# A change to a kernel

A Trainium2 kernel in Tile. Each change is traced through the code before it is run; then its result is given, and at the end why.

## The inputs

From the reference program:

~~~python
D_MODEL = 1024
BATCH = 1
SEQ = 1024
DEPTH = 1
DEC_BATCH = 1
DEC_SEQ = 64
PAST_LEN = 512
CHUNK = 64
QBLK = 128
D_MIX = D_MODEL
N_MIXERS = 4
G_WIDTH = D_MIX // N_MIXERS
HEAD_DIM = 64
N_HEADS = G_WIDTH // HEAD_DIM
CONV_W = 31
N_MEM = 256
MEM_HEADS = 4
MEM_HEAD_DIM = D_MODEL // MEM_HEADS
D_FF = 4 * D_MODEL
EPS = 1e-6
NEG_BIG = -1e30
SPLIT_SIZES = (G_WIDTH, G_WIDTH, G_WIDTH, G_WIDTH, G_WIDTH, N_HEADS, G_WIDTH, G_WIDTH, G_WIDTH, G_WIDTH, G_WIDTH, G_WIDTH, G_WIDTH)
P_IN = 12 * G_WIDTH + N_HEADS
kernel_name = 'hybrid_streaming_encoder_step'
_first_inputs = setup_inputs
_narrow_inputs = setup_inputs
~~~

The reference program's inputs, by name, type and shape:

~~~text
x_prompt: float32 [1, 1024, 1024]
x_sample: float32 [1, 64, 1024]
mem_prompt: float32 [1, 256, 1024]
cache_conv: float32 [1, 1, 30, 256]
cache_fox_k: float32 [1, 1, 512, 4, 64]
cache_fox_v: float32 [1, 1, 512, 4, 64]
cache_fox_logf: float32 [1, 1, 512, 4]
state_hgrn: float32 [1, 1, 4, 64, 64]
cache_sb_k: float32 [1, 1, 512, 4, 64]
cache_sb_v: float32 [1, 1, 512, 4, 64]
cache_mem_k: float32 [1, 1, 256, 4, 256]
cache_mem_v: float32 [1, 1, 256, 4, 256]
norm_mix: float32 [1, 1024]
w_in: float32 [1, 1024, 3076]
b_fox_f: float32 [1, 4]
conv_w: float32 [1, 31, 256]
conv_b: float32 [1, 256]
conv_ln_g: float32 [1, 256]
conv_ln_b: float32 [1, 256]
hgrn_lb: float32 [1, 256]
hgrn_norm: float32 [1, 64]
w_out: float32 [1, 1024, 1024]
norm_mem: float32 [1, 1024]
w_mq: float32 [1, 1024, 1024]
w_mk: float32 [1, 1024, 1024]
w_mv: float32 [1, 1024, 1024]
w_mo: float32 [1, 1024, 1024]
norm_ffn: float32 [1, 1024]
w_up: float32 [1, 1024, 4096]
w_down: float32 [1, 4096, 1024]
norm_final: float32 [1024]
~~~

## The kernel

This version passes the check below. Parts that the changes do not touch are left out, as marked.

~~~python
from contextlib import ExitStack
import concourse.bass as bass
import concourse.tile as tile
from concourse import mybir
from concourse._compat import with_exitstack
from concourse.masks import make_identity
F32 = mybir.dt.float32
F32R = mybir.dt.float32r
BF16 = mybir.dt.bfloat16
U8 = mybir.dt.uint8
AF = mybir.ActivationFunctionType
ALU = mybir.AluOpType
PSUM = bass.MemoryType.PSUM
DRAM = bass.MemoryType.DRAM
P = 128
D = 1024
KD = D // P
SP = 1024
SS = 64
T = SP + SS
# ... lines 21 to 23 left out
HD = 64
# ... lines 25 to 33 left out
PROJ_ORDER = "sb0 h0 sb1 ff cv fox0 h1 fox1 kv".split()
# ... lines 35 to 39 left out
def kernel_body(ctx: ExitStack, tc: tile.TileContext, *args):
    nc = tc.nc
    (x_prompt, x_sample, mem_prompt, cache_conv, cache_fox_k, cache_fox_v, cache_fox_logf,
     state_hgrn, cache_sb_k, cache_sb_v, cache_mem_k, cache_mem_v,
     norm_mix, w_in, b_fox_f, conv_w, conv_b, conv_ln_g, conv_ln_b, hgrn_lb, hgrn_norm,
     w_out, norm_mem, w_mq, w_mk, w_mv, w_mo, norm_ffn, w_up, w_down, norm_final) = args[:31]
# ... lines 46 to 49 left out
    w_in, w_out, w_mq, w_mk, w_mv, w_mo = w_in[0], w_out[0], w_mq[0], w_mk[0], w_mv[0], w_mo[0]
    w_up, w_down = w_up[0], w_down[0]
# ... lines 52 to 55 left out
    def act(out, in_, func, **kw):
        nc.scalar.activation(out=out, in_=in_, func=func, **kw)
    V, Q = nc.vector, nc.gpsimd
    nc.scalar.preload_act_table_set("natural_log_exp_and_others")
    const = ctx.enter_context(tc.tile_pool(name="const", bufs=1))
# ... lines 61 to 63 left out
    V.tensor_copy(out=ident_bf, in_=ident)
# ... lines 65 to 70 left out
    def causal(name, strict):
        m = const.tile([P, P], BF16, name=name)
        Q.memset(m, 0.0)
        Q.affine_select(out=m, in_=m, compare_op=ALU.is_ge, fill=NEG, base=-1 if strict else 0,
                        pattern=[[-1, P]], channel_multiplier=1)
        m2 = const.tile([P, SS], BF16, name=name + "2")
        Q.memset(m2, 0.0)
        for o in (0, 64):
            Q.affine_select(out=m2[o:o + 64], in_=m2[o:o + 64], compare_op=ALU.is_ge, fill=NEG,
# ... lines 80 to 85 left out
    for m in LEVELS[1:]:
        nb = 64 // m
        f = const.tile([P, nb], F32, name=f"lf{m}", tag="lvlf", bufs=1)
        Q.memset(f, 1.0)
        Q.affine_select(out=f, in_=f, compare_op=ALU.is_ge, fill=0.0, base=0,
                        pattern=[[-2 * m, nb]], channel_multiplier=1)
        Q.affine_select(out=f, in_=f, compare_op=ALU.is_ge, fill=0.0, base=m - 1,
                        pattern=[[2 * m, nb]], channel_multiplier=-1)
        u = const.tile([P, nb], U8, name=f"lu{m}")
        Q.tensor_copy(out=u, in_=f)
        lvl[m] = u
    def gain(src, name, queue=Q):
        t = const.tile([P, KD], F32, name=name)
        queue.dma_start(out=t, in_=src.rearrange("(k p) -> p k", p=P))
        return t
    g_mix = gain(norm_mix[0], "g_mix", nc.sync)
    g_mem = gain(norm_mem[0], "g_mem")
    g_ffn = gain(norm_ffn[0], "g_ffn")
    cvec = const.tile([P, 3, 2], F32, name="cvec")
    for j, v in enumerate((conv_b, conv_ln_g, conv_ln_b)):
        Q.dma_start(out=cvec[:, j, :], in_=v[0].rearrange("(k p) -> p k", p=P))
    hnorm = const.tile([P, 1], F32, name="hnorm")
    for o in (0, 64):
# ... lines 109 to 119 stand in the diff
        V.tensor_tensor(out=t, in0=y, in1=y, op=ALU.mult)
        V.scalar_tensor_tensor(out=t, in0=t, scalar=-0.5, in1=v, op0=ALU.mult, op1=ALU.mult)
        V.scalar_tensor_tensor(out=y, in0=t, scalar=1.5, in1=y, op0=ALU.add, op1=ALU.mult)
        return y
    def softplus_tail(out, z):
        act(out, z, AF.Abs)
        act(out, out, AF.Exp, scale=-1.0)
        act(out, out, AF.Ln, bias=1.0)
    def sigmoid(out, z):
        softplus_tail(out, z)
        V.scalar_tensor_tensor(out=out, in0=z, scalar=0.0, in1=out, op0=ALU.min, op1=ALU.subtract)
        act(out, out, AF.Exp)
    def split(hi, lo, src):
        act(hi, src, AF.Copy)
        V.tensor_tensor(out=lo, in0=src, in1=hi.bitcast(F32), op=ALU.subtract)
    wp = ctx.enter_context(tc.tile_pool(name="wp", bufs=2))
    early = {}
    def fetch_w(src, r0, kt, c0, cols=P):
        raw = wp.tile([P, KD, P], F32, name="wr", tag="wr")[:, :kt, :cols]
        nc.sync.dma_start(out=raw, in_=src[r0:r0 + kt * P, c0:c0 + cols].rearrange("(k p) c -> p k c", p=P))
        return raw
    def load_w(src, r0, kt, c0, dst=None):
        raw = early.pop(c0) if src is w_in and c0 in early else fetch_w(src, r0, kt, c0)
        hi, lo = dst or (wp.tile([P, KD, P], F32R, name=nm, tag=nm) for nm in ("wh", "wl"))
        split(hi[:, :kt], lo[:, :kt], raw)
        return hi, lo
    def mm3(ps, w, a, kt=KD, group=0):
        prio = tc.cur_priority
        for k in range(kt):
# ... lines 149 to 153 left out
            mm(ps, w[1][:, k], ah, False, k == kt - 1)
            if group and k % group == group - 1:
                tc.cur_priority = prio
    dram = ctx.enter_context(tc.tile_pool(name="dram", bufs=1, space=DRAM))
    xT_d = dram.tile([P, KD, T], F32, name="xT_d")
    pj_d = dram.tile([12, P, T], F32, name="pj_d")
    mkT_d = dram.tile([KD, P, NMEM], F32, name="mkT_d")
    mix_d = dram.tile([KD, P, T], F32, name="mix_d")
    x2_d = dram.tile([KD, P, T], F32, name="x2_d")
    hid_d = dram.tile([DFF // (2 * P), 7, P, 576], F32, name="hid_d")
    TT = [(i * P, P) for i in range(SP // P)] + [(SP, SS)]
    CH = [(0, 512), (512, 256), (768, 320)]
    GR = ((0, 512, [(0, 512)]), (512, 576, [(0, 320), (320, 256)]))
    pools = [ctx.enter_context(tc.tile_pool(name="ap", bufs=16))]
    mx = ExitStack()
    hx_ = mx.enter_context(tc.tile_pool(name="hx", bufs=16))
    def pair(which):
        return [pools[which].tile([P, 576], F32R, name="ap", tag="ap") for _ in range(2)]
    def pair0():
        return [hx_.tile([P, 512], F32R, name="hx", tag="hx") for _ in range(2)]
    hx = [[pair0() for _ in range(KD)], [pair(0) for _ in range(KD)]]
    def h_at(k, t0, n):
        g = 0 if t0 < 512 else 1
        t0 -= GR[g][0]
        return hx[g][k][0][:, t0:t0 + n], hx[g][k][1][:, t0:t0 + n]
    ps_mm = mx.enter_context(tc.tile_pool(name="ps_mm", bufs=2, space=PSUM))
    att = mx.enter_context(tc.tile_pool(name="att", bufs=2))
    wk = mx.enter_context(tc.tile_pool(name="wk", bufs=2))
    rb = wk.tile([P, T], F32, name="rb", tag="rb", bufs=1)
    with ExitStack() as pa:
        xa = pa.enter_context(tc.tile_pool(name="xa", bufs=1))
        ps_a = pa.enter_context(tc.tile_pool(name="ps_a", bufs=4, space=PSUM))
        ss = xa.tile([P, 9], F32, name="ss")
        V.memset(ss, 0.0)
        junk = att.tile([P, 2, D], BF16, name="junk", tag="vn")
        xt = []
        for i, (t0, n) in enumerate(TT):
            xt.append((att.tile([P, T], F32, name=f"xt{i}", tag=("vn", "qT")[i - 7])[:, :D] if i >= 7 else
                       xa.tile([P, D], F32, name=f"xt{i}")))
            nc.sync.dma_start(out=xt[i][:n], in_=x_prompt[t0:t0 + n] if i < 8 else x_sample)
            if i in (3, 6):
                c = (C_SK, C_SV)[i // 3 - 1]
                early[c] = fetch_w(w_in, 0, KD, c)
        def stats(c0, cn, tiles):
            for i in tiles:
                n = TT[i][1]
                if i % 2:
                    V.tensor_tensor_reduce(out=junk[:n, 1], in0=xt[i][:n], in1=xt[i][:n], scale=1.0, scalar=0.0,
                                           op0=ALU.mult, op1=ALU.add, accum_out=ss[:n, i:i + 1])
                else:
                    act(junk[:n, 0], xt[i][:n], AF.Square, accum_out=ss[:n, i:i + 1])
            r = rstd_chain(xa, len(tiles), ss[:, tiles[0]:tiles[0] + len(tiles)], "ra", scale=1.0 / D)
            pr = ps_a.tile([P, 512], F32, name="pr", tag="pr", bufs=1)
            for j, i in enumerate(tiles):
                n = TT[i][1]
                dg = xa.tile([P, P], F32, name="dg", tag="dg", bufs=2)
                V.tensor_scalar(out=dg[:n, :n], in0=ident[:n, :n], scalar1=r[:n, j:j + 1], scalar2=None, op0=ALU.mult)
                mm(pr[:, j * P:j * P + n], ones[:n], dg[:n, :n], True, True)
            act(rb[:, c0:c0 + cn], pr[:, :cn], AF.Copy)
        for c0, cn in CH:
            tiles = [i for i, (t0, n) in enumerate(TT) if c0 <= t0 < c0 + cn]
            for k in range(KD):
                px = ps_a.tile([P, 512], F32, name="px", tag="px")
                for i in tiles:
                    t0, n = TT[i]
                    nc.tensor.transpose(px[:, t0 - c0:t0 - c0 + n], xt[i][:n, k * P:(k + 1) * P], ident[:n, :n])
                hi, lo = h_at(k, c0, cn)
                act(hi, px[:, :cn], AF.Identity, scale=g_mix[:, k:k + 1])
                V.scalar_tensor_tensor(out=lo, in0=px[:, :cn], scalar=g_mix[:, k:k + 1], in1=hi.bitcast(F32),
                                       op0=ALU.mult, op1=ALU.subtract)
                xs = xa.tile([P, 512], F32, name="xs", tag="xs", bufs=4)
                if k % 2:
                    V.tensor_copy(out=xs[:, :cn], in_=px[:, :cn])
                else:
                    act(xs[:, :cn], px[:, :cn], AF.Copy)
                nc.sync.dma_start(out=xT_d[:, k, c0:c0 + cn], in_=xs[:, :cn])
            stats(c0, cn, tiles)
    ps_zl = mx.enter_context(tc.tile_pool(name="ps_zl", bufs=1, space=PSUM))
    ps_zs = mx.enter_context(tc.tile_pool(name="ps_zs", bufs=1, space=PSUM))
    ps_tr = mx.enter_context(tc.tile_pool(name="ps_tr", bufs=1, space=PSUM))
    ps_hg = mx.enter_context(tc.tile_pool(name="ps_hg", bufs=1, space=PSUM))
    ps_cv = mx.enter_context(tc.tile_pool(name="ps_cv", bufs=1, space=PSUM))
    hc = mx.enter_context(tc.tile_pool(name="hc", bufs=1))
# ... lines 237 to 248 left out
    def project(c0, sink, src=w_in, moving=h_at, chunks=CH):
        together([(c0, sink)], src, moving, chunks)
    def products(work):
        ps = ps_mm.tile([P, 512], F32, name="pm", tag="mm")
# ... lines 253 to 261 left out
    def together(parts, src=w_in, moving=h_at, chunks=CH):
        ws = [load_w(src, 0, KD, c0) for c0, _ in parts]
        for j, (t0, n) in enumerate(chunks):
            for w, (_, sink) in zip(ws, parts):
                ps = products(lambda ps: mm3(ps[:, :n], w, lambda k: moving(k, t0, n), group=4))
                hand_over(sink(ps[:, :n], j))
    def project_narrow(c0, cols, sink):
        w = fetch_w(w_in, 0, KD, c0, cols)
        for j, (t0, n) in enumerate(CH):
            def work(ps):
                for part in range(2):
                    for k in range(KD):
                        c = 32 * (k % 4)
                        mm(ps[c:c + cols, :n], w[:, k], h_at(k, t0, n)[part].bitcast(F32), part == 0 and k < 4,
# ... lines 276 to 278 left out
    def natural(src, j, out_p, out_s, cs, keep=None):
        t0, n = CH[j]
        i0, nf = t0 // P, n // P
        ps = ps_mm.tile([P, 4, P], F32, name="pn", tag="mm")
# ... lines 283 to 320 left out
        for src, out in ((w_mk, mk_p), (w_mv, mv_p)):
# ... lines 322 to 333 left out
    held = []
    tiles = {}
# ... lines 336 to 363 left out
        tiles[kind, hp] = qT, kT, vn
# ... lines 365 to 370 left out
    def halves(t):
        return t[:, :PAST], t[:, PAST:]
# ... lines 373 to 378 left out
        ps = ps_tr.tile([P, 4, P], F32, name="pc", tag="tr")
# ... lines 380 to 388 left out
        V.scalar_tensor_tensor(out=v, in0=z1, scalar=0.0, in1=v, op0=ALU.min, op1=ALU.subtract)
        V.tensor_tensor_scan(out=v[:, ::-1], data0=z[:, n - 1:0:-1], data1=v[:, ::-1], initial=-NEG,
                             op0=ALU.add, op1=ALU.subtract)
        act(v, v, AF.Exp, scale=-1.0)
# ... lines 393 to 395 left out
        V.tensor_reduce(out=mxv[:, 0:1], in_=z, axis=mybir.AxisListType.X, op=ALU.max, negate=True)
        p = score_buf("fp")[:, :n]
        act(p, z, AF.Exp, bias=mxv[:, 0:1], accum_out=mxv[:, 1:2])
        V.reciprocal(out=mxv[:, 1:2], in_=mxv[:, 1:2])
        act(p, p, AF.Copy, scale=mxv[:, 1:2])
# ... lines 401 to 468 left out
        for cols, kk in ((slice(0, PAST), kc), (slice(PAST, n), [t[:, SP:T] for t in k])):
# ... lines 470 to 503 left out
        V.tensor_tensor_scan(out=c[:, :n], data0=src, data1=src, initial=prev[0] if prev[0] is not None else 0.0,
                             op0=ALU.add, op1=ALU.bypass)
        prev[0] = wk.tile([4, 1], F32, name="ckl", tag="ckl")
        V.tensor_copy(out=prev[0], in_=c[:, n - 1:n])
        for c0 in range(0, n, 256):
# ... lines 509 to 521 left out
        ps = ps_cv.tile([P, 4, P], F32, name="plc", tag="cv")
# ... lines 523 to 525 left out
        V.tensor_copy(out=lf.rearrange("p (a b) -> p a b", a=4), in_=ps[:4])
        ck_sum(lf, PAST, SP)
    def sink_f(ps, j):
        t0, n = CH[j]
        fz = wk.tile([4, 512], F32, name="fz", tag="nat")[:, :n]
# ... lines 531 to 534 left out
        V.tensor_tensor(out=fz, in0=fz, in1=rb[0:4, t0:t0 + n], op=ALU.mult)
        act(fz, fz, AF.Identity, bias=bff)
        softplus_tail(fl, fz)
        V.scalar_tensor_tensor(out=fl, in0=fz, scalar=0.0, in1=fl, op0=ALU.min, op1=ALU.subtract)
# ... lines 539 to 596 left out
    HW = CW - 1
    CN = 288
# ... lines 599 to 605 left out
    ps = ps_cv.tile([P, 4, 64], F32, name="pcw", tag="cv")
# ... lines 607 to 609 left out
    V.tensor_copy(out=cwT, in_=ps[:, 0:2, :CW])
    hT = const.tile([P, 2, HW], F32, name="hT")
    V.tensor_copy(out=hT, in_=ps[:, 2:4, :HW])
    def lane_conv():
        tails = [None, None]
        for t0, n in [(t, min(CN, SP - t)) for t in range(0, SP, CN)] + [(SP, SS)]:
# ... lines 616 to 655 left out
            sq = [ct_(f"sq{ct}", f"ce{ct}", CN + HW)[:, :n] for ct in range(2)]
# ... lines 657 to 675 left out
        return hc.tile([P, CX], F32, name=name, tag=tag or name, **({"bufs": bufs} if bufs else {}))
# ... lines 677 to 682 left out
    def lane_hgrn():
        state = {}
        step = 0
        for hp, (t0, n) in [(hp, c) for hp in range(2) for c in ((0, 384), (384, 384), (768, 320))]:
# ... lines 687 to 701 left out
            act(kk, z, AF.Exp, scale=-1.0)
            b = ht("hb")[:, :n]
# ... lines 704 to 706 left out
            def nat(src, name):
                d = hc.tile([P, 3, P], F32, name=name, tag=name)
                ps = ps_hg.tile([P, 3, P], F32, name="ph" + name, tag="hg")
                for g, (g0, gn) in enumerate(groups):
                    nc.tensor.transpose(ps[:gn, g], src[:, g0:g0 + gn], ident)
                evac(d[:, :nf], ps[:, :nf])
                if tail:
                    Q.memset(d[SS:, nf], 0.0)
# ... lines 715 to 718 left out
            def level(m):
# ... lines 720 to 729 left out
                act(xv[:, :, :m], xv[:, :, :m], AF.Exp, scale=-1.0)
                V.tensor_tensor(out=q0[0:64, :, m:], in0=xv[0:64, :, m:], in1=qv[0:64, :, m:], op=ALU.mult)
                Q.tensor_tensor(out=q1[64:128, :, m:], in0=xv[64:128, :, m:], in1=qv[64:128, :, m:], op=ALU.mult)
                Q.tensor_tensor(out=ykv[:, :, :m], in0=xv[:, :, :m], in1=kv[:, :, :m], op=ALU.mult)
                return m, yk, yq
            _, yk, yq = level(64)
# ... lines 736 to 740 left out
            for two in ((32, 16), (8, 4), (2, 1)):
                pz = ps_hg.tile([P, 2, 3, 2, 32], F32, name="pz", tag="hg")
                ready = []
                for m in two:
                    ready.append(level(m))
# ... lines 746 to 751 left out
                for li, (m, yk, yq) in enumerate(ready):
                    nb = 32 // m
                    for par in range(2):
                        r = slice(64 * par, 64 * par + 64)
# ... lines 756 to 763 left out
            V.tensor_tensor(out=dq, in0=q, in1=kk, op=ALU.mult)
# ... lines 765 to 767 left out
            V.tensor_tensor(out=tv, in0=vT, in1=pd[:, :n], op=ALU.mult)
            ke = ht("hke", "hd")[:, :n]
            for g0, gn in groups:
                act(ke[:, g0:g0 + gn], b[:, g0:g0 + gn], AF.Exp, scale=-1.0, bias=b[:, g0 + gn - 1:g0 + gn])
            Q.tensor_tensor(out=ke, in0=ke, in1=kk, op=ALU.mult)
# ... lines 773 to 776 left out
            Q.tensor_tensor(out=qe, in0=q, in1=eb, op=ALU.mult)
            yield 3
            o = ht("ho", "hq")[:, :n]
            for gi, (g0, gn) in enumerate(groups):
# ... lines 781 to 786 left out
                for h2 in range(2):
                    sl = slice(64 * h2, 64 * h2 + 64)
                    mm(po[sl, :gn], vn[:, gi, sl], sc[:, s_at + gi, h2, :gn], True, s0 is None)
                    if s0 is not None:
# ... lines 791 to 793 left out
                for h2 in range(2):
                    sl = slice(64 * h2, 64 * h2 + 64)
                    mm(pst[sl], kn[:, gi, sl], vn[:, gi, sl], True, True)
                s1 = hc.tile([P, HD], F32, name=f"s1{hp}", tag=f"st{hp}", bufs=2)
                if s0 is None:
                    V.tensor_copy(out=s1, in_=pst)
                else:
                    V.scalar_tensor_tensor(out=s1, in0=s0, scalar=eb[:, g0 + gn - 1:g0 + gn], in1=pst,
                                           op0=ALU.mult, op1=ALU.add)
                if gn == P:
                    state[hp] = s1
                if gn == SS or t0 + g0 + gn == SP:
                    dst = hg_s if gn == SS else hg_p
                    nc.sync.dma_start(out=dst[0, 0, 2 * hp:2 * hp + 2].rearrange("h k v -> (h k) v"), in_=s1)
            yield 3
            sq = ht("hsq", "hd")[:, :n]
            act(sq, o, AF.Square)
            pm = ps_hg.tile([P, 512], F32, name="phm", tag="hg")
            mm(pm[:, :n], ones_b, sq, True, True)
            gT = ht("hg", "hv")[:, :n]
            nc.sync.dma_start(out=gT, in_=pj_d[10 + hp][:, t0:t0 + n])
            r = rstd_chain(hc, n, pm[:, :n], ("hd", ("hx", 2), "hz"), scale=1.0 / HD)
            V.tensor_tensor(out=o, in0=o, in1=r, op=ALU.mult)
            sg = ht("hsg", "hlf")[:, :n]
            sigmoid(sg, gT)
            V.tensor_tensor(out=sg, in0=sg, in1=gT, op=ALU.mult)
            V.scalar_tensor_tensor(out=o, in0=o, scalar=hnorm, in1=sg, op0=ALU.mult, op1=ALU.mult)
            nc.sync.dma_start(out=mix_d[4 + hp][:, t0:t0 + n], in_=o)
            yield 4
    class Lane:
        def __init__(self, steps, rate, prio):
            self.steps, self.rate, self.prio, self.t, self.need = steps, rate, prio, 0.0, None
        def ready(self):
            return self.need is None or self.need in done
# ... lines 828 to 845 left out
            ln.t += y * ln.rate
    tc.cur_priority = PR_END
    def split_mix(k, src, t0, n, which):
        nc.sync.dma_start(out=src, in_=mix_d[k][:, t0:t0 + n])
        pr = pair(which)
        split(pr[0][:, :n], pr[1][:, :n], src)
        return pr
    n = GR[0][1]
    stage = [att.tile([P, 2 * n], F32, name="mix", tag=tag, bufs=b) for tag, b in (("qT", 2), ("kT", 1), ("vn", 2))]
    stage = [t[:, i * n:(i + 1) * n] for t in stage for i in range(2)]
# ... lines 856 to 866 stand in the diff
    def wide():
        return unit("aq")
    def sumsq(g):
        n = GR[g][1]
        s2 = wide()
        for k in range(KD):
            sq = s2 if k == 0 else wide()
            act(sq[:, :n], xT[g][k], AF.Square)
# ... lines 875 to 887 stand in the diff
        V.scalar_tensor_tensor(out=hf[:, :cn], in0=xT[g][k][:, c0:c0 + cn], scalar=gains[:, k:k + 1],
                               in1=rr[:, c0:c0 + cn], op0=ALU.mult, op1=ALU.mult)
        return hf
    def rms_apply(g, gains, rr, which):
        dst = [pair(which) for _ in range(KD)]
        for c0, cn in GR[g][2]:
            for k in range(KD):
# ... lines 895 to 903 stand in the diff
            for c0, cn in GR[g][2]:
                ps = psum.tile([P, 512], F32, name="pa", tag="mm")
                mm3(ps[:, :cn], w, lambda k: (a[k][0][:, c0:c0 + cn], a[k][1][:, c0:c0 + cn]), kt)
                xs = xT[g][m][:, c0:c0 + cn]
# ... lines 908 to 915 stand in the diff
        ps4 = pm_.enter_context(tc.tile_pool(name="ps4", bufs=2, space=PSUM))
        def mem_kv(h, sample):
            kr = mw.tile([P, 2, G], F32, name="kr", tag="kr")
            vr = mw.tile([P, 2, G], F32, name="vr", tag="vr")
            vsrc = cache_mem_v if sample else mv_p
            nc.sync.dma_start(out=vr, in_=vsrc[0, 0, :, h, :].rearrange("(i p) d -> p i d", p=P))
            if sample:
                nc.sync.dma_start(out=kr, in_=cache_mem_k[0, 0, :, h, :].rearrange("(i p) d -> p i d", p=P))
                ps = ps3.tile([P, 2, 2, P], F32, name="pkt", tag="tr")
# ... lines 925 to 933 left out
            split(kh, kl, kT)
            vh = mw.tile([P, 2, G], F32R, name="vh", tag="vh", bufs=2)
            vl = mw.tile([P, 2, G], F32R, name="vl", tag="vl", bufs=2)
            split(vh, vl, vr)
            return kh, kl, vh, vl
        def mem_block(qp, op, kv, c0, n):
            kh, kl, vh, vl = kv
            pT = [mw.tile([P, 2, 512], F32R, name=f"pT{s}", tag=f"pT{s}") for s in range(2)]
            for i in range(0, n, P):
                w = min(P, n - i)
                ts = slice(c0 + i, c0 + i + w)
# ... lines 945 to 952 left out
                V.tensor_scalar(out=sv[:w, 0:1], in0=sv[:w, 0:1], scalar1=-1.0, scalar2=None, op0=ALU.mult)
                p = mw.tile([P, G], F32, name="mp", tag="mp", bufs=2)
                act(p[:w], ps[:w], AF.Exp, bias=sv[:w, 0:1], accum_out=sv[:w, 1:2])
                V.reciprocal(out=sv[:w, 1:2], in_=sv[:w, 1:2])
                V.tensor_scalar(out=p[:w], in0=p[:w], scalar1=sv[:w, 1:2], scalar2=None, op0=ALU.mult)
# ... lines 958 to 960 left out
                split(pT[0][:, :, i:i + w], pT[1][:, :, i:i + w], pt[:, :, :w])
            for d in range(2):
                po = ps4.tile([P, 512], F32, name="pmo", tag="po")
                ds_ = slice(d * P, (d + 1) * P)
# ... lines 965 to 968 left out
                split(op[d][0][:, c0:c0 + n], op[d][1][:, c0:c0 + n], po[:, :n])
        LATER = 10 ** 5
        def load_x(g, k):
            t0, n, _ = GR[g]
            nc.sync.dma_start(out=xT[g][k], in_=xT_d[:, k, t0:t0 + n])
        def mem_q(g, h, h2):
            qp = [pair2(), pair2()]
            for d in range(2):
                w = load_w(w_mq, 0, KD, (2 * h + d) * P)
                for c0, cn in GR[g][2]:
                    ps = ps1.tile([P, 512], F32, name="pq", tag="mm")
                    tc.cur_priority += LATER
                    mm3(ps[:, :cn], w, lambda k: (h2[k][0][:, c0:c0 + cn], h2[k][1][:, c0:c0 + cn]), group=4)
                    tc.cur_priority -= LATER
                    qf = mw.tile([P, 512], F32, name="qf", tag="qf")
                    act(qf[:, :cn], ps[:, :cn], AF.Copy, scale=1.0 / 16.0)
                    split(qp[d][0][:, c0:c0 + cn], qp[d][1][:, c0:c0 + cn], qf[:, :cn])
# ... lines 986 to 992 left out
        def ahead(m):
            load_x(0, m)
            if m == 1:
                t0, n, _ = GR[1]
                mix.append([split_mix(k, wide()[:, :n], t0, n, 1) for k in range(KD)])
        dense_add(0, w_out, 0, KD, mix[0], ps1, ahead)
        h2 = rms_apply(0, g_mem, rms_stats(0, ps2, "sc"), 0)
        dense_add(1, w_out, 0, KD, mix[1], ps1, lambda m: load_x(1, m))
        for g in range(2):
            rr = rms_stats(1 - g, ps2, "sc")
            qp, om = {0: mem_q(g, 0, h2)}, []
            for h in range(H):
                if h < H - 1:
                    qp[h + 1] = mem_q(g, h + 1, h2)
                om += mem_att(g, h, qp.pop(h))
# ... lines 1008 to 1024 stand in the diff
        return psm.tile([P, 2, 512], F32, name="pz", tag="z", bufs=3)
    def halves(t):
        return t.rearrange("p (j n) -> p j n", j=2)
    def mul(ps, w, b, start, cols):
        for k, (bh, bl) in enumerate(b):
            last = k == len(b) - 1
            mm(ps, w[0][:, k], bh[:, cols], start and k == 0, False, skip_group_check=not start)
            mm(ps, w[0][:, k], bl[:, cols], False, False, skip_group_check=not start)
            mm(ps, w[1][:, k], bh[:, cols], False, last, skip_group_check=not start)
    def mul2(ps, w, b, start, n=N2):
        mul(ps[:, 0, :HN], w, b, start, slice(0, HN))
        mul(ps[:, 1, :n - HN], w, b, start, slice(HN, n))
    def split_pool(hi, lo, src):
# ... lines 1038 to 1069 stand in the diff
        return pr
    def sums(a11, a12, a21, a22, s1, eng):
        eng.tensor_tensor(out=s1, in0=a21, in1=a22, op=ALU.add)
# ... lines 1073 to 1094 stand in the diff
        plus(halves(c12), halves(t1), Z[:, :, :HN])
# ... lines 1096 to 1117 stand in the diff
        Q.tensor_tensor(out=t4[:, :N1], in0=c21[:, :N1], in1=t2[:, :N1], op=ALU.subtract)
        for f, t in ((B11, c11), (T1, c12), (B21, c21), (T2, t2), (B22, c22), (T3, t3), (T4, t4)):
            nc.sync.dma_start(out=hid_d[i, f, :, :WIDTH[f]], in_=t[:, :WIDTH[f]])
    fz_ctx.close()
    wq = ctx.enter_context(tc.tile_pool(name="wq", bufs=2))
    fq = ctx.enter_context(tc.tile_pool(name="fq", bufs=6))
    fs = ctx.enter_context(tc.tile_pool(name="fs", bufs=2))
    NJ = KD // 2
    xT = [[unit("xt")[:, :n] for k in range(KD)] for g, (t0, n, _) in enumerate(GR)]
    for j in range(NJ):
        for k in (2 * j, 2 * j + 1):
            for g, (t0, n, _) in enumerate(GR):
                nc.sync.dma_start(out=xT[g][k], in_=x2_d[k][:, t0:t0 + n])
    a1 = [unit("xt")[:, :N1] for j in range(NJ)]
    places = ([lambda: pools[0].tile([P, 576], F32R, name="ap", tag="ap")] * 16
              + [lambda: fq.tile([P, 576], F32R, name="fq", tag="fq")] * 6
              + [lambda: unit("ap", F32R)] * 14 + [lambda: unit("aq", F32R)] * 8)
    turn = [0]
    def place():
        turn[0] += 1
# ... lines 1138 to 1144 stand in the diff
                raw = unit("aq")[:, :n]
                nc.sync.dma_start(out=raw, in_=hid_d[i, f, :, :n])
                pr = [place()[:, :n] for _ in range(2)]
# ... lines 1148 to 1169 stand in the diff
            t = GR[g][0] + c0 + i
            np_ = max(0, min(w, SP - t))
            ss = fs.tile([P, 2], F32, name="fss", tag="fss")
            ps = banks()
            yt = [unit("aq") for _ in range(2)]
            for kb in range(2):
                for k in range(4):
                    nc.tensor.transpose(ps[:w, kb, k * P:(k + 1) * P], xT[g][4 * kb + k][:, c0 + i:c0 + i + w], ident)
                act(yt[kb][:w, :512], ps[:w, kb], AF.Square, accum_out=ss[:w, kb:kb + 1])
            V.tensor_tensor(out=ss[:w, 0:1], in0=ss[:w, 0:1], in1=ss[:w, 1:2], op=ALU.add)
            r = rstd_chain(fs, 1, ss[:w, 0:1], "rf", scale=1.0 / D, parts=w)
            for kb in range(2):
                V.scalar_tensor_tensor(out=yt[kb][:w, :512], in0=ps[:w, kb], scalar=r, in1=gf[kb][:w, :512],
                                       op0=ALU.mult, op1=ALU.mult)
                ys = slice(kb * 512, (kb + 1) * 512)
                if np_:
                    nc.sync.dma_start(out=y_p[t:t + np_, ys], in_=yt[kb][:np_, :512])
                if np_ < w:
                    nc.sync.dma_start(out=y_s[t + np_ - SP:t + w - SP, ys], in_=yt[kb][np_:w, :512])
# ... lines 1189 to 1195 stand in the diff
                nc.sync.dma_start(out=gf[i][:, :512], in_=norm_final[i * 512:(i + 1) * 512].partition_broadcast(P))
# ... lines 1197 to 1210 stand in the diff
                tmp = unit("aq")[:, :N1]
                act(tmp, W, AF.Copy)
# ... lines 1213 to 1231 stand in the diff
            if end:
                plus(x21, x21, a1[j])
# ... lines 1234 to 1255 stand in the diff
        'state_hgrn', 'cache_sb_k', 'cache_sb_v', 'cache_mem_k', 'cache_mem_v',
        'norm_mix', 'w_in', 'b_fox_f', 'conv_w', 'conv_b', 'conv_ln_g', 'conv_ln_b', 'hgrn_lb', 'hgrn_norm',
        'w_out', 'norm_mem', 'w_mq', 'w_mk', 'w_mv', 'w_mo', 'norm_ffn', 'w_up', 'w_down', 'norm_final']
_KV = (1, 1, SP, H, HD)
_KVS = (1, 1, SS, H, HD)
_OUTS = [(1, SP, D), (1, SS, D), (1, 1, CW - 1, G), _KV, _KV, (1, 1, SP, H), (1, 1, H, HD, HD), _KV, _KV,
         (1, 1, NMEM, 4, 256), (1, 1, NMEM, 4, 256),
         (1, 1, CW - 1, G), _KVS, _KVS, (1, 1, SS, H), (1, 1, H, HD, HD), _KVS, _KVS]
def kernel(**inputs):
    import numpy as _np
# ... lines 1266 to 1271 left out
    for name in _INS:
        a = _np.ascontiguousarray(inputs[name])
        arrays[f"in_{name}_dram"] = a
        args.append(nc.dram_tensor(f"in_{name}_dram", a.shape, _mybir.dt.from_np(a.dtype), kind="ExternalInput").ap())
    for i, shape in enumerate(_OUTS):
        args.append(nc.dram_tensor(f"out_{i}_dram", shape, _mybir.dt.float32, kind="ExternalOutput").ap())
# ... lines 1278 to 1281 left out
~~~

## The check

Each version is built for the chip and then run in the instruction-level simulator with its race detector on. The run must end, and the outputs must be finite and agree with the reference within bounds. A version can fail by a data race, a semaphore race, a deadlock, NaN or inf, wrong values, a read of memory that it has not written, or a refusal by the build. The simulator fills memory that was never written with NaN and refuses most reads of bytes that still belong to an earlier tile. Tile gives a tile its slot at its first write; tiles of one tag take their slots in the order in which the code first writes them, while other ready work may be reordered; a deadlock over slots is found when the kernel is built.

## Change 1, to the kernel above

~~~diff
--- before.py
+++ after.py
@@ -109,11 +109,14 @@
         Q.dma_start(out=hnorm[o:o + 64], in_=hgrn_norm[0].rearrange("(p o) -> p o", o=1))
     bff = const.tile([4, 1], F32, name="bff")
     Q.dma_start(out=bff, in_=b_fox_f[0].rearrange("(p o) -> p o", o=1))
-    def rstd_chain(pool, n, mean_sq, tag, scale=1.0, parts=P, out=None):
+    def rstd_chain(pool, n, mean_sq, tag, scale=1.0, parts=P, out=None, tiles=None):
         tags = [tag + c for c in "vyt"] if isinstance(tag, str) else tag
         tags = [dict(tag=g) if isinstance(g, str) else dict(zip(("tag", "bufs"), g)) for g in tags]
-        v, y, t = (out if c == "y" and out is not None else pool.tile([P, n], F32, name="rs" + c, **g)[:parts]
-                   for c, g in zip("vyt", tags))
+        if tiles:
+            v, y, t = tiles[0][:, :n], out, tiles[1][:, :n]
+        else:
+            v, y, t = (out if c == "y" and out is not None else pool.tile([P, n], F32, name="rs" + c, **g)[:parts]
+                       for c, g in zip("vyt", tags))
         V.tensor_scalar(out=v, in0=mean_sq, scalar1=scale, scalar2=EPS, op0=ALU.mult, op1=ALU.add)
         act(y, v, AF.Ln)
         act(y, y, AF.Exp, scale=-0.5)
@@ -856,11 +859,11 @@
     stage += [wk.tile([P, n], F32, name="mix", tag="st") for _ in range(2)]
     mix = [[split_mix(k, stage[k], 0, n, 0) for k in range(KD)]]
     mx.close()
-    UB = {"ap": 16, "aq": 12, "xt": 20}
-    up_ = ctx.enter_context(tc.tile_pool(name="up", bufs=16))
-    pools.append(up_)
+    units = {tag: ctx.enter_context(tc.tile_pool(name=tag + "2", bufs=n))
+             for tag, n in (("ap", 16), ("xt", 20), ("aq", 12))}
+    pools.append(units["ap"])
     def unit(tag, dt=F32):
-        return up_.tile([P, 576], dt, name=tag, tag=tag, bufs=UB[tag])
+        return units[tag].tile([P, 576], dt, name=tag, tag=tag)
     xT = [[unit("xt")[:, :n] for k in range(KD)] for g, (t0, n, _) in enumerate(GR)]
     def pair2():
         return [unit("aq", F32R) for _ in range(2)]
@@ -875,13 +878,14 @@
             if k:
                 V.tensor_tensor(out=s2[:, :n], in0=s2[:, :n], in1=sq[:, :n], op=ALU.add)
         return s2
-    def rms_stats(g, psum, tag):
+    def rms_stats(g, psum, tag, tiles=None):
         s2 = sumsq(g)
         rr = unit("xt")
         for c0, cn in GR[g][2]:
             ps = psum.tile([P, 512], F32, name="pr", tag=tag)
             mm(ps[:, :cn], ones, s2[:, c0:c0 + cn], True, True)
-            rstd_chain(up_, cn, ps[:, :cn], [("xt", UB["xt"])] * 3, scale=1.0 / D, out=rr[:, c0:c0 + cn])
+            rstd_chain(units["xt"], cn, ps[:, :cn], "xxx", scale=1.0 / D, out=rr[:, c0:c0 + cn],
+                       tiles=tiles or (unit("xt"), unit("xt")))
         return rr
     def normed(g, k, gains, rr, c0, cn):
         hf = unit("xt")
@@ -895,9 +899,9 @@
                 hf = normed(g, k, gains, rr, c0, cn)
                 split(dst[k][0][:, c0:c0 + cn], dst[k][1][:, c0:c0 + cn], hf[:, :cn])
         return dst
-    def dense_add(g, src, r0, kt, a, psum, ahead=None, store=False):
+    def dense_add(g, src, r0, kt, a, psum, ahead=None, store=False, after=None):
         t0, n, _ = GR[g]
-        for m in range(KD):
+        for m in (0, 4, 1, 5, 2, 6, 3, 7) if after else range(KD):
             w = load_w(src, r0, kt, m * P)
             if ahead:
                 ahead(m)
@@ -908,8 +912,11 @@
                 V.tensor_tensor(out=xs, in0=xs, in1=ps[:, :cn], op=ALU.add)
             if store:
                 nc.sync.dma_start(out=x2_d[m][:, t0:t0 + n], in_=xT[g][m])
+            if after:
+                after(m)
+    pm1 = ExitStack()
+    ps1 = pm1.enter_context(tc.tile_pool(name="ps1", bufs=3, space=PSUM))
     with ExitStack() as pm_:
-        ps1 = pm_.enter_context(tc.tile_pool(name="ps1", bufs=3, space=PSUM))
         mw = pm_.enter_context(tc.tile_pool(name="mw", bufs=1))
         ps2 = pm_.enter_context(tc.tile_pool(name="ps2", bufs=2, space=PSUM))
         ps3 = pm_.enter_context(tc.tile_pool(name="ps3", bufs=1, space=PSUM))
@@ -1008,17 +1015,16 @@
             HALF = KD // 2
             dense_add(g, w_mo, 0, HALF, om[:HALF], ps1)
             if g == 0:
-                h2 = rms_apply(1, g_mem, rr, 0)
+                rm1, h2 = rr, rms_apply(1, g_mem, rr, 0)
+                dense_add(g, w_mo, HALF * P, KD - HALF, om[HALF:], ps1, store=True)
             else:
                 rr0, h3 = rr, rms_apply(0, g_ffn, rr, 0)
-            dense_add(g, w_mo, HALF * P, KD - HALF, om[HALF:], ps1, store=True)
     N1, N2, HN = 512, 576, 288
     NU = DFF // (2 * P)
     B11, T1, B21, T2, B22, T3, T4 = range(7)
     WIDTH = {B11: N1, B21: N1, T4: N1, T1: N2, T2: N2, B22: N2, T3: N2}
     fz_ctx = ExitStack()
     fz = fz_ctx.enter_context(tc.tile_pool(name="fz", bufs=12))
-    psm = ctx.enter_context(tc.tile_pool(name="psm", bufs=2, space=PSUM))
     def bank():
         return psm.tile([P, 512], F32, name="pw", tag="w", bufs=2)
     def banks():
@@ -1038,32 +1044,44 @@
         act(hi, src, AF.Copy)
         Q.tensor_tensor(out=lo, in0=src, in1=hi.bitcast(F32), op=ALU.subtract)
     t1s = [fz.tile([P, N2], F32, name=f"t1_{i}", bufs=1) for i in range(2)]
-    for t in t1s:
-        Q.memset(t[:, N1:], 0.0)
-    rr1 = rms_stats(1, psm, "w")
-    late = [lambda: fz.tile([P, N2], F32R, name="fz", tag="fz")] * 12
-    late = [lambda: unit("aq", F32R)] * 12 + late
+    late = [lambda: unit("aq", F32R)] * 12 + [lambda: fz.tile([P, N2], F32R, name="fz", tag="fz")] * 12
     hb = {B11: h3[:4], B21: h3[4:]}
     for f in (T2, T1, B22):
         hb[f] = [[late.pop(0)() for _ in range(2)] for k in range(4)]
     for f in (T3, T4):
         hb[f] = [[unit("xt", F32R) for _ in range(2)] for k in range(4)]
-    for k in range(4):
-        h12 = normed(1, k, g_ffn, rr1, 0, N2)
-        h11 = normed(0, k, g_ffn, rr0, 0, N1)
+    def scaled(g, k, rr):
+        n = GR[g][1]
+        hf = unit("ap")
+        V.scalar_tensor_tensor(out=hf[:, :n], in0=xT[g][k], scalar=g_ffn[:, k:k + 1], in1=rr[:, :n],
+                               op0=ALU.mult, op1=ALU.mult)
+        return hf
+    def forms(m):
+        if m < 4:
+            return
+        k = m - 4
+        h11, h21 = scaled(0, k, rr0), scaled(0, k + 4, rr0)
+        h12 = scaled(1, k, rm1)
         V.tensor_tensor(out=h11[:, :N1], in0=h12[:, :N1], in1=h11[:, :N1], op=ALU.subtract)
         act(h11[:, N1:], h12[:, N1:], AF.Copy)
-        h22 = normed(1, k + 4, g_ffn, rr1, 0, N2)
-        t2 = unit("xt")
+        h22 = scaled(1, k + 4, rm1)
+        t2 = unit("ap")
         V.tensor_tensor(out=t2, in0=h22, in1=h11, op=ALU.subtract)
         split(*hb[T2][k], t2)
         split(*hb[T1][k], h11)
         split(*hb[B22][k], h22)
         Q.tensor_tensor(out=h12, in0=h22, in1=h12, op=ALU.subtract)
         split_pool(*hb[T3][k], h12)
-        h21 = normed(0, k + 4, g_ffn, rr0, 0, N1)
         Q.tensor_tensor(out=h21[:, :N1], in0=h21[:, :N1], in1=t2[:, :N1], op=ALU.subtract)
         split_pool(hb[T4][k][0][:, :N1], hb[T4][k][1][:, :N1], h21[:, :N1])
+    dense_add(1, w_mo, HALF * P, KD - HALF, om[HALF:], ps1, store=True, after=forms)
+    pm1.close()
+    psm = ctx.enter_context(tc.tile_pool(name="psm", bufs=2, space=PSUM))
+    q = rms_stats(1, psm, "w", t1s)
+    V.reciprocal(out=rm1[:, :N2], in_=rm1[:, :N2])
+    V.tensor_tensor(out=q, in0=q, in1=rm1, op=ALU.mult)
+    for t in t1s:
+        Q.memset(t[:, N1:], 0.0)
     def wform(src):
         pr = [unit("ap", F32R)[:, :4 * P].rearrange("p (k c) -> p k c", k=4) for _ in range(2)]
         split(*pr, src)
@@ -1073,22 +1091,29 @@
         eng.tensor_tensor(out=a21, in0=a11, in1=a21, op=ALU.subtract)
         eng.tensor_tensor(out=a11, in0=s1, in1=a11, op=ALU.subtract)
         eng.tensor_tensor(out=a12, in0=a12, in1=a11, op=ALU.subtract)
-    def square(c):
-        act(c, c, AF.Relu)
-        act(c, c, AF.Square)
+    def square(out, c, scale=None):
+        if scale is None:
+            act(out, c, AF.Relu)
+        else:
+            V.scalar_tensor_tensor(out=out, in0=c, scalar=0.0, in1=scale, op0=ALU.max, op1=ALU.mult)
+        act(out, out, AF.Square)
     def plus(out, a, b, eng=V):
         eng.tensor_tensor(out=out, in0=a, in1=b, op=ALU.add)
     for i in range(NU):
         r1 = fetch_w(w_up, 0, KD, 2 * i * P)
         r2 = fetch_w(w_up, 0, KD, (2 * i + 1) * P)
-        wh, wl = (wp.tile([P, KD, P], F32R, name=nm, tag=nm) for nm in ("wh", "wl"))
-        split(wh, wl, r1)
-        s1 = unit("ap")[:, :4 * P].rearrange("p (k c) -> p k c", k=4)
+        pa, pb = ([wp.tile([P, KD, P], F32R, name=nm, tag=nm) for nm in ("wh", "wl")] for _ in range(2))
+        split(*pa, r1)
+        s1 = fz.tile([P, 4, P], F32, name="s1", tag="s1", bufs=1)
         sums(r1[:, :4], r1[:, 4:], r2[:, :4], r2[:, 4:], s1, V)
-        S2, S1, S4, S3, A22 = (wform(r) for r in (r1[:, :4], s1, r1[:, 4:], r2[:, :4], r2[:, 4:]))
+        S2, S1 = wform(r1[:, :4]), wform(s1)
+        S3 = wform(r2[:, :4])
+        S4, A22 = [t[:, :4] for t in pb], [t[:, 4:] for t in pb]
+        split(*S4, r1[:, 4:])
+        split(*A22, r2[:, 4:])
         t1 = t1s[i % 2]
         W, Z, X = bank(), banks(), banks()
-        mul(W, (wh[:, :4], wl[:, :4]), hb[B11], True, slice(0, N1))
+        mul(W, [t[:, :4] for t in pa], hb[B11], True, slice(0, N1))
         act(t1[:, :N1], W, AF.Copy)
         mul2(Z, S2, hb[T2], True)
         c12 = unit("ap")
@@ -1096,22 +1121,21 @@
         mul2(X, S1, hb[T1], True)
         c22 = unit("ap")
         plus(halves(c22), halves(t1), X[:, :, :HN])
-        mul(W, (wh[:, 4:], wl[:, 4:]), hb[B21], False, slice(0, N1))
+        mul(W, [t[:, 4:] for t in pa], hb[B21], False, slice(0, N1))
         c11 = unit("ap")
-        act(c11[:, :N1], W, AF.Relu)
-        act(c11[:, :N1], c11[:, :N1], AF.Square)
+        square(c11[:, :N1], W)
+        mul2(Z, S3, hb[T3], False)
+        plus(halves(c22), halves(c22), Z[:, :, :HN])
+        square(c22, c22, q)
         mul2(X, S4, hb[B22], False)
         plus(halves(c12), halves(c12), X[:, :, :HN])
-        square(c12)
-        mul2(Z, S3, hb[T3], False)
-        plus(halves(c22), halves(c22), Z[:, :, :HN])
-        square(c22)
+        square(c12, c12, q)
         mul2(Z, A22, hb[T4], False, N1)
         c21 = unit("ap")
         plus(c21[:, :HN], t1[:, :HN], Z[:, 0, :HN])
         plus(c21[:, HN:N1], t1[:, HN:N1], Z[:, 1, :N1 - HN])
-        square(c21[:, :N1])
-        t3, t2, t4 = (unit("xt") for _ in range(3))
+        square(c21[:, :N1], c21[:, :N1])
+        t3, t2, t4 = unit("xt"), unit("xt"), unit("ap")
         Q.tensor_tensor(out=t3, in0=c22, in1=c12, op=ALU.subtract)
         Q.tensor_tensor(out=c12[:, :N1], in0=c12[:, :N1], in1=c11[:, :N1], op=ALU.subtract)
         Q.tensor_tensor(out=t2, in0=c22, in1=c12, op=ALU.subtract)
@@ -1138,7 +1162,7 @@
         return places[(turn[0] - 1) % len(places)]()
     def hidden(c):
         hb = {}
-        for f in (B11, T1, B21, T2, B22, T3, T4):
+        for f in (B11, T2, T1, B21, T3, B22, T4):
             hb[f] = []
             n = WIDTH[f]
             for i in (2 * c, 2 * c + 1):
@@ -1148,22 +1172,7 @@
                 (split_pool if f in (T3, T4) else split)(*pr, raw)
                 hb[f].append(pr)
         return hb
-    def down_w(c, j):
-        raw = wp.tile([P, KD, P], F32, name="wr", tag="wr").rearrange("p (k m) c -> p k m c", m=2)
-        nc.sync.dma_start(out=raw.rearrange("p k m c -> p k (m c)"),
-                          in_=w_down[4 * c * P:4 * (c + 1) * P, 2 * j * P:2 * (j + 1) * P].rearrange(
-                              "(k p) c -> p k c", p=P))
-        raw = raw.rearrange("p (k h) m c -> p h m k c", h=2)
-        return [raw[:, h, m] for m in range(2) for h in range(2)]
     gf = []
-    count = [0]
-    def wpair():
-        count[0] += 1
-        return [(wp, wq)[count[0] % 2].tile([P, KD, P], F32R, name=nm, tag=nm) for nm in ("wh", "wl")]
-    def form(dst, slot, src, n=2):
-        pr = [t[:, slot:slot + n] for t in dst]
-        split(*pr, src)
-        return pr
     def finish(g, c0, n):
         for i in range(0, n, P):
             w = min(P, n - i)
@@ -1189,7 +1198,7 @@
     NC = DFF // (4 * P)
     for c in range(NC):
         hb = hidden(c)
-        end = c == NC - 1
+        end, rest = c == NC - 1, []
         if end:
             for i in range(2):
                 gf.append(unit("ap"))
@@ -1197,14 +1206,25 @@
         for j in range(NJ):
             x11, x21 = xT[0][2 * j], xT[0][2 * j + 1]
             x12, x22 = xT[1][2 * j], xT[1][2 * j + 1]
-            a11, a12, a21, a22 = down_w(c, j)
-            p1, p2 = wpair(), wpair()
-            A11, A12 = form(p1, 0, a11), form(p1, 2, a12)
+            raw = wp.tile([P, KD, P], F32, name="wr", tag="wr")
+            nc.sync.dma_start(out=raw.rearrange("p (k m) c -> p k (m c)", m=2),
+                              in_=w_down[4 * c * P:4 * (c + 1) * P, 2 * j * P:2 * (j + 1) * P].rearrange(
+                                  "(k p) c -> p k c", p=P))
+            pa = [wp.tile([P, KD, P], F32R, name=nm, tag=nm) for nm in ("wh", "wl")]
+            pb = [wq.tile([P, KD, P], F32R, name=nm, tag=nm) for nm in ("wh", "wl")]
+            split(*(t[:, :4] for t in pa), raw[:, 0::2])
             s1 = fs.tile([P, 2, P], F32, name="s1", tag="s1")
-            sums(a11, a12, a21, a22, s1, Q)
-            if not end:
-                S1, S4 = form(p1, 4, s1), form(p2, 4, a12)
-            S2, S3, A22 = form(p2, 0, a11), form(p2, 2, a21), form(p2, 6, a22)
+            sums(raw[:, 0::4], raw[:, 2::4], raw[:, 1::4], raw[:, 3::4], s1, Q)
+            if end:
+                p = [place()[:, :4 * P].rearrange("p (k c) -> p k c", k=4) for _ in range(2)]
+                split(*(t[:, :2] for t in p), s1)
+                split(*(t[:, 2:] for t in p), raw[:, 2::4])
+                rest.append([[t[:, i:i + 2] for t in p] for i in (0, 2)])
+            else:
+                split(*(t[:, 4:6] for t in pa), s1)
+            split(*pb, raw)
+            A11, A12, S1 = ([t[:, i] for t in pa] for i in (slice(0, 4, 2), slice(1, 4, 2), slice(4, 6)))
+            S2, S4, S3, A22 = ([t[:, i::4] for t in pb] for i in (0, 2, 1, 3))
             W, Z = bank(), banks()
             mul(W, A11, hb[B11], True, slice(0, N1))
             if c:
@@ -1213,19 +1233,19 @@
                 plus(a1[j], a1[j], tmp, Q)
             else:
                 act(a1[j], W, AF.Copy)
+            mul2(Z, S2, hb[T2], True)
+            plus(halves(x12), halves(x12), Z[:, :, :HN])
             if not end:
                 X = banks()
                 mul2(X, S1, hb[T1], True)
                 plus(halves(x22), halves(x22), X[:, :, :HN])
             mul(W, A12, hb[B21], False, slice(0, N1))
             plus(x11, x11, W)
-            mul2(Z, S2, hb[T2], True)
-            plus(halves(x12), halves(x12), Z[:, :, :HN])
+            mul2(Z, S3, hb[T3], False)
+            plus(halves(x22), halves(x22), Z[:, :, :HN])
             if not end:
                 mul2(X, S4, hb[B22], False)
                 plus(halves(x12), halves(x12), X[:, :, :HN])
-            mul2(Z, S3, hb[T3], False)
-            plus(halves(x22), halves(x22), Z[:, :, :HN])
             mul2(Z, A22, hb[T4], False, N1)
             plus(x21[:, :HN], x21[:, :HN], Z[:, 0, :HN])
             plus(x21[:, HN:], x21[:, HN:], Z[:, 1, :N1 - HN])
@@ -1234,22 +1254,15 @@
                 plus(x12[:, :N1], x12[:, :N1], a1[j], Q)
                 plus(x22[:, :N1], x22[:, :N1], a1[j], Q)
         if end:
-            ws = []
-            for j in range(NJ):
-                a11, a12, a21, a22 = down_w(c, j)
-                p = wpair()
-                s1 = fs.tile([P, 2, P], F32, name="s1", tag="s1")
-                sums(a11, a12, a21, a22, s1, Q)
-                ws.append((form(p, 0, s1), form(p, 2, a12)))
             finish(0, 0, N1)
             for c0, cn in GR[1][2]:
                 cols = slice(c0, c0 + cn)
                 for j in range(NJ):
                     x12, x22 = xT[1][2 * j][:, cols], xT[1][2 * j + 1][:, cols]
                     W = bank()[:, :cn]
-                    mul(W, ws[j][0], hb[T1], True, cols)
+                    mul(W, rest[j][0], hb[T1], True, cols)
                     plus(x22, x22, W)
-                    mul(W, ws[j][1], hb[B22], False, cols)
+                    mul(W, rest[j][1], hb[B22], False, cols)
                     plus(x12, x12, W)
                 finish(1, c0, cn)
 _INS = ['x_prompt', 'x_sample', 'mem_prompt', 'cache_conv', 'cache_fox_k', 'cache_fox_v', 'cache_fox_logf',
~~~

### Trace

1. The hunks, in order.
   - `rstd_chain` gains `tiles`, so scratch v and t may come from the caller.
   - The pool `up` becomes three pools `units`: ap 16, xt 20, aq 12 slots.
   - `rms_stats` passes two scratch tiles, either xt or the caller's.
   - `dense_add` gains `after` and the order 0,4,1,5,2,6,3,7. `ps1` moves to `pm1`.
   - In the head loop, `rm1` is kept, and the second half for g=1 is postponed.
   - `psm` opens later. `forms(m)` builds the Winograd operands inside the postponed `dense_add`. Then come `q = rms_stats(1, psm, "w", t1s)` and `q = q * 1/rm1`.
   - The up loop gets a new `square` with scale, new weight packing and a new product order; `s1` is now in fz and `t4` in ap.
   - The down loop drops `down_w`, `wpair` and `form`, uses strided slices of `raw`, and keeps `rest` for the end.

2. `rstd_chain` with `tiles`: `v, y, t = tiles[0][:, :n], out, tiles[1][:, :n]`. The tag "xxx" only builds unused dicts. v is written by `V.tensor_scalar` before `act(y, v, AF.Ln)`, and t is written by the product of y with y before its use. With `t1s`, each tile is [P, 576] and the chunks are 320 and 256 wide, so the shapes fit. The later `Q.memset(t[:, N1:], 0.0)` writes columns from 512 on, which these uses do not touch. No fault here.

3. The arithmetic of the postponed scale. Group 1 columns carry `rm1` instead of the ffn statistic, and `q` is ffn rstd divided by `rm1`, per column. Winograd's C12 and C22 are linear in the group 1 columns alone: the h11 and h21 parts cancel. So `square(c12, c12, q)` computes (max(c,0)·q)², which is right because q is positive. c11 and c21 hold group 0 columns and use rr0 throughout. The column padding of the operands from 512 to 576 is filled by `act(h11[:, N1:], h12[:, N1:], AF.Copy)`. The values come out right if the program runs.

4. PSUM. `ps1` uses 3 banks until `pm1.close()`. `psm` then has w with 2 banks and z with 3 × 2 = 6 banks, together 8, which is the bank count the Trainium skill's PSUM page gives. `rms_stats(1, psm, "w", ...)` comes after psm opens, so the name is bound. That closes the bank question.

5. The order inside `dense_add(..., after=forms)`. For m = 4, k = 0: `forms(4)` reads `xT[1][0]` and `xT[1][4]`, both finished by the order 0,4. For m = 5, k = 1 the order 1,5 serves, and for m = 7, k = 3 the order 3,7. `xT[0]` was finished in the g = 0 trip, so rr0 and its scaled reads are of final data. No stale read.

6. Who holds which aq slots when `q` is made? The list is `late = [lambda: unit("aq", F32R)] * 12 + [... fz ...] * 12`, popped for f in (T2, T1, B22), four k, two tiles each. T2 takes 8 aq, T1 at k = 0 and 1 takes 4 aq, which makes 12. T1 at k = 2, 3 and all of B22 take the 12 fz. The pool aq has 12 slots.
   First writes by trip of `forms`: k=0 writes T2[0] and T1[0], 4 slots; k=1 writes T2[1] and T1[1], 8 slots; k=2 writes T2[2], 10; k=3 writes T2[3], 12. Every aq slot is now held by an operand.

7. Does `rms_stats(1, psm, "w", t1s)` need an aq slot? It begins with `s2 = sumsq(g)`, and sumsq has `s2 = wide()` and `sq = s2 if k == 0 else wide()`, where `wide()` returns `unit("aq")`. The `t1s` argument replaces only the two rstd scratch tiles, not these. So s2 is the first aq tile written after the twelve, and Tile keeps first writes of one tag in code order, so it cannot be moved ahead of T2[3].

8. Can one of the twelve be released before s2 is written? The readers are `mul2(Z, S2, hb[T2], True)` and `mul2(X, S1, hb[T1], True)` in every trip of `for i in range(NU)`, with NU = 4096/256 = 16. A slot is released only after the reads of trip 15.
   Trip 0 needs q: `square(c22, c22, q)` and `square(c12, c12, q)`. Without q, c22 and c12 of trip 0 are never finished, and their `hid_d` stores never go out, so any ap slots they take would stay held. Each trip asks for further ap tiles (c12, c22, c11, c21, t4 and the wform pairs) from 16 slots, of which at least c12 and c22, once written, would stay stuck per trip. By trip 8 those two alone would hold all 16, so trip 15 cannot be reached. Hence s2 waits for trip 15's reads, and trip 15 waits for q, which comes from s2. The cycle closes on every schedule.

9. Is the xt tag a second place? Before the change rms_stats(1) came ahead of the operands, so `xT[1]` could go as `normed` consumed it. Now sumsq reads `xT[g][k]` for g = 1 after `forms`. In `forms`, live xt tiles are 16 xT + rm1 + rr0 = 18, with 2 free of 20.
   Trip k=0: T3[0] takes 2. `xT[0][0]` and `xT[0][4]` go, and T4[0] takes those 2. Trip k=1: `xT[0][1]` and `xT[0][5]` go, and T3[1] takes them. T4[1] needs 2 more, and none is free, because the 8 tiles of `xT[1]` wait for sumsq. At the end the demand would be 8 xT[1] + rm1 + 16 operands = 25 against 20 slots. The only work that could free xT[1] is sumsq, whose s2 stands behind T2[2] and T2[3] in the aq order. Those two come from t2, which lies in ap, so they may be written, but step 8 then holds s2. This is the same cycle reached from the other tag.

10. The remaining places, briefly. The up loop's `pb` halves are split from `r1[:, 4:]` and `r2[:, 4:]` after `sums`, so they hold S4 and A22. The down loop's `raw[:, 0::2]` holds k-row m=0 entries, a11 at 0::4, a12 at 2::4, a21 at 1::4 and a22 at 3::4, and `split(*pb, raw)` follows `sums`, so S2, S4, S3, A22 take modified a11, a12, a21, a22. `A11, A12` come from `pa`, split before `sums`. `rest` uses place() tiles written before use. No separate fault is seen.

11. Weighing. The values and banks hold; the slots do not. The twelve aq operands fill the pool before sumsq asks for one, and they are freed only by matmuls that need the result of that sumsq. The xt count of 25 against 20 adds to it. Neither depends on timing, so a deadlock over slots, found when the kernel is built, is the forecast.

Verdict before the run: it deadlocks (chance of passing: 4 in 100).

### Result

The version deadlocked.

~~~text
DeadlockException: Deadlock detected!
Tile xt_11720 (needed by I-12004, InstTensorTensor from kernel.py::1045) is waiting for a slot of tag 'xt' (without tag= or offset=, a tile's tag is its name) of pool 'xt2' (bufs=20); all of that tag's slots are held by xt_11707, xt_11708, xt_11709, xt_11710, xt_11711, xt_11712, xt_11715, xt_11716, xt_11717, xt_11718, xt_11719, xt_8035, xt_8036, xt_8037, xt_8038, xt_8039, xt_8040, xt_8041, xt_8042, xt_8947.
Tile aq_12103 (needed by I-12104, InstActivation from kernel.py::57) is waiting for a slot of tag 'aq' (without tag= or offset=, a tile's tag is its name) of pool 'aq2' (bufs=12); all of that tag's slots are held by aq_11683, aq_11684, aq_11685, aq_11686, aq_11687, aq_11688, aq_11689, aq_11690, aq_11691, aq_11692, aq_11693, aq_11694.
Tile wr_12569 (needed by I-12570, InstDMACopy from kernel.py::142) is waiting for a slot of tag 'wr' (without tag= or offset=, a tile's tag is its name) of pool 'wp' (bufs=2); all of that tag's slots are held by wr_12358, wr_12360.
Tile wh_12362 (needed by I-12366, InstActivation from kernel.py::57) is waiting for a slot of tag 'wh' (without tag= or offset=, a tile's tag is its name) of pool 'wp' (bufs=2); all of that tag's slots are held by wh_12151, wh_12153.
If the tiles on a line above must be live at the same time, raise bufs= for their tag or give some of them another tag.
  line 1291, in kernel: with _tile.TileContext(nc) as tc:
~~~

## Trying a fix

Steps 6 to 9 found it. aq_12103 is `s2` of the last `sumsq`, barred by operands aq_11683 to aq_11694. xt_11720 is the low half of `hb[T4][2]`, barred by eleven operands, one statistic and `xT[1]` (xt_8035 to xt_8042). The wr and wh lines follow.

~~~diff
--- before.py
+++ after.py
@@ -870,9 +870,9 @@
     def wide():
         return unit("aq")
-    def sumsq(g):
+    def sumsq(g, tag):
         n = GR[g][1]
-        s2 = wide()
+        s2 = unit(tag)
         for k in range(KD):
-            sq = s2 if k == 0 else wide()
+            sq = s2 if k == 0 else unit(tag)
             act(sq[:, :n], xT[g][k], AF.Square)
             if k:
@@ -880,5 +880,5 @@
         return s2
     def rms_stats(g, psum, tag, tiles=None):
-        s2 = sumsq(g)
+        s2 = sumsq(g, "ap" if tiles else "aq")
         rr = unit("xt")
         for c0, cn in GR[g][2]:
~~~

With `t1s` passed, the squares use ap. At the stall only `h21` of k = 2 and `h12`, `h21` of k = 3 should hold ap slots, so `s2` fits among 16. Its reads free eight xt slots; five operands and `q` follow. In the up loop, 16 operands, `q`, `t3` and `t2` need 19 of 20. No pool grows. The main risk is a fault in the up or down loop that the deadlock hid. Chance of passing: 83 in 100.

The patched version passed the check.

The pass bears out the forecast: with the squares in `ap` the build completes and the values agree, though the patched version was not run on a chip. It cures both slot cycles and keeps the postponed scale. The try's count of `ap` holders left out the up loop. By the numbering `wr_12358` and `wr_12360` belong to trip 1, so trip 0 had already written `S2`, `S1` and `S3`, and at least the `S3` pair was still held, since its product waits for `hb[T3][3]`. In the patched version these tiles stand behind `s2` and the `sq` tiles in slot order, so they cannot take the slots that the squares need. The two hunks were tested only together.

## Why change 1 failed

The deciding rule is the check's statement that a tile gets its slot at its first write, in code order within a tag. A statistic therefore cannot take a slot from operands written earlier whose last readers need that statistic. Before the change `rr1 = rms_stats(1, psm, "w")` stood ahead of the twelve `aq` operands, so its squares took and returned their `aq` slots first.

The pass supports this: only the tag of the squares was changed.

On a chip. The build stops while the instructions are being ordered, so no program exists and nothing reaches a chip.

The trace in hindsight. Steps 6 to 8 decided it: twelve `aq` operands, the thirteenth request, and `q` needed before the operands are released. That `q` is needed first is read from the code.

Step 9 is false in "T4[1] needs 2 more, and none is free". `scaled` writes `ap`, so all of `xT[0]` and `rr0` can be released. By their numbering both T4[1] tiles are likely among the held ones, and the wait is at the second T4[2] tile. Its 25 against 20 stands: 8 + 1 + 16.

In the patched version that second shortage clears once `sumsq` has read `xT[1]`. Step 8's trip 8 is only a bound: the `wh` wait shows an earlier stop. Step 10 is wrong to call `a22` modified: `sums` writes `s1`, `a21`, `a11` and `a12` and only reads `a22`; the slices it names are right, and the passing values agree with them.

To carry over. When a computation is moved behind the first writes of long-lived tiles, check every tile its helpers draw, not only the scratch passed in, against the slots those tiles hold until their last reader, and whether that reader needs, directly or through other waits, the result of the computation.
